# A change to a kernel

A Trainium2 kernel in raw Bass. Each change is traced through the code before it is run; then its result is given, and at the end why.

## The inputs

From the reference program:

~~~python
D_MODEL = 1024
BATCH = 1
SEQ = 512
DEPTH = 1
CHUNK = 64
N_META = 16
PAD = CHUNK - N_META
A_KDIM = 128
A_HEADS = D_MODEL // A_KDIM
A_FDIM = A_HEADS * A_KDIM
A_WIDTH = D_MODEL // 2
A_VDIM = A_WIDTH // A_HEADS
POOL_WINDOWS = (2, 4, 8, 16)
B_GROUPS = 4
B_WIDTH = D_MODEL // 2
B_GDIM = B_WIDTH // B_GROUPS
N_BRANCH = 2
SPLITS = (A_FDIM, 2 * A_FDIM, 2 * A_FDIM + A_WIDTH, 2 * A_FDIM + 2 * A_WIDTH,
          2 * A_FDIM + 2 * A_WIDTH + B_WIDTH, 2 * A_FDIM + 2 * A_WIDTH + B_WIDTH + D_MODEL)
IN_COLS = 2 * A_FDIM + 2 * A_WIDTH + B_WIDTH + N_BRANCH * D_MODEL
D_FF = ((8 * D_MODEL // 3 + 127) // 128) * 128
CONV_W = 3
EPS = 1e-6
DEPTH_2 = 2
HEAD_DIM = 64
N_Q_HEADS = 12
N_KV_HEADS_A = 4
N_MEM_HEADS = 4
N_MEM = 256
MIX_WIDTH = (N_Q_HEADS + N_MEM_HEADS) * HEAD_DIM
W_IN_A = (N_Q_HEADS + 2 * N_KV_HEADS_A + N_MEM_HEADS) * HEAD_DIM
W_IN_B = (3 * N_Q_HEADS + N_MEM_HEADS) * HEAD_DIM
WINDOW = 128
BLOCK = 128
GRID_W = 64
NA_ROWS_MAX = 8
NA_COLS = 16
def setup_inputs(seed=0):
    out = dict(first_inputs(seed))
    for name, value in second_inputs(seed + 1).items():
        if name != "x":
            out[name + "_2"] = value
    return out
def setup_inputs(seed=0):
    import zlib
    import numpy as np
    out = dict(_drawn_inputs(seed))
    spreads = {}
    factors = {'b_f': 8.0,
     'head_norm_g': 2.733,
     'conv_b': 8.0,
     'norm_mix_2': 6.479,
     'norm_ffn_2': 2.726,
     'norm_mem_2': 8.0,
     'norm_final_2': 2.875,
     'sink_a_2': 4.831}
    for name, (base, spread) in spreads.items():
        noise = np.random.default_rng([zlib.crc32(name.encode()), seed]).standard_normal(out[name].shape)
        drawn = base * np.exp(spread * noise) if base else spread * noise
        out[name] = __import__('jax').numpy.asarray(drawn.astype(out[name].dtype))
    for name, factor in factors.items():
        out[name] = (out[name] * factor).astype(out[name].dtype)
    return out
~~~

## The kernel

This version passes the check below. Parts that the changes do not touch are left out, as marked.

~~~python
from contextlib import ExitStack
import concourse.bass as bass
from concourse import mybir
from concourse.alu_op_type import AluOpType as ALU
ACT = mybir.ActivationFunctionType
AX = mybir.AxisListType
F32 = mybir.dt.float32
F32R = mybir.dt.float32r
U8 = mybir.dt.uint8
P = 128
D = 1024
KD = D // P
SEQ = 512
META = 16
T1 = META + SEQ
# ... lines 16 to 18 left out
VD = 64
# ... lines 20 to 27 left out
HD = 64
QH = 12
KVA = 4
MH = 4
AH = QH + MH
NMEM = 256
GRID_R, GRID_C = 8, 64
BC = GRID_C // 4
NEG = -1e30
SLOT = FH * P
UNIT = KD * P
def columns():
    at, n = {}, 0
    for name, width in (("lb0", 8), ("lb1", 8), ("norm1", 8), ("b_f", 8), ("head_g", 4), ("pool_scale", 4),
                        ("norm2", 8), ("conv_w", 3 * FT), ("conv_b", FT), ("final_g", 8), ("mix_g", 16),
                        ("ffn_g", 16), ("mem_g", 8), ("out_g", 8), ("sink", QH)):
        at[name] = n
        n += width
    at["all"] = n
# ... lines 47 to 54 stand in the diff
    return at
def build(nc, t):
    pc, cc = columns(), constant_columns()
    ctx = ExitStack()
    with ctx:
        def sem(name):
            return ctx.enter_context(nc.semaphore(name))
        fixed = [(nc.sbuf_usable_end - nc.sbuf_bytes_remaining + 31) // 32 * 32]
        def sb(at, name, shape, dt=F32):
            size = 1 if dt == U8 else 4
            for n in shape[1:]:
                size *= n
            x = nc.alloc_sbuf_tensor_at(name, shape, dt, offset=at[0])
# ... lines 68 to 75 stand in the diff
        tiny = sb(fixed, "tiny", [P, 1])
        minus = sb(fixed, "minus", [P, 4])
        tails = [fixed[0] + 4 * SLOT * i + 4 * UNIT for i in (0, 1, 4, 5)]
        raw = [sb(fixed, f"raw{i}", [P, SLOT]) for i in range(2)]
        w_at = [fixed[0] + 4 * SLOT * i for i in range(2)]
        w_hi = [sb(fixed, f"w_hi{i}", [P, SLOT], F32R) for i in range(2)]
        w_lo = [sb(fixed, f"w_lo{i}", [P, SLOT], F32R) for i in range(2)]
        H = sb(fixed, "H", [P, KD, T1])
        z_hi = sb(fixed, "z_hi", [P, KD, T1], F32R)
        z_lo = sb(fixed, "z_lo", [P, KD, T1], F32R)
        region = fixed[0]
        at = [region]
# ... lines 88 to 95 left out
        at = [first_rows]
# ... lines 97 to 102 left out
        at = [scratch]
# ... lines 104 to 111 left out
        at = [scratch + 5 * 4 * T1]
# ... lines 113 to 115 left out
        at = [region + 2 * HEADS * 4 * T1]
        mix_hi = sb(at, "mix_hi", [P, KD, T1], F32R)
        mix_lo = sb(at, "mix_lo", [P, KD, T1], F32R)
        at = [region]
# ... lines 120 to 123 left out
        si = sb(at, "si", [P, T1])
        gv = sb(at, "gv", [P, T1])
        ffn_end = at[0]
# ... lines 127 to 132 stand in the diff
        memory_end = at[0]
# ... lines 134 to 141 stand in the diff
        neg_max = [sb(at, f"neg_max{i}", [P, 4]) for i in range(3)]
        row_sum = [sb(at, f"row_sum{i}", [P, 4]) for i in range(3)]
        sink_exp = [sb(at, f"sink_exp{i}", [P, 4]) for i in range(3)]
# ... lines 145 to 152 stand in the diff
        v_tok = sb(at, "v_tok", [P, 4, QH * HD])
        assert at[0] <= scratch
        scaled_heads = [sb([scratch + i * 4 * 2 * T1], f"scaled_heads{i}", [P, 2, SEQ]) for i in range(2)]
        att_scale = sig
        first_bias = sb([scratch], "bias0", [P, GRID_R * (48 + 32 + 32)])
        ls_first = sb([scratch + 2 * 4 * T1], "ls0", [P, 4, 3 * P])
        assert 4 * 4 * 3 * P <= 3 * 4 * T1
        ls_second = [sb([tails[b]], f"ls1_{b}", [P, 3 * P]) for b in range(4)]
        rpb_raw = [sb([w_at[i] + 4 * UNIT], f"rpb_raw{i}", [P, GRID_R, 48]) for i in range(2)] + [rpb_last]
        assert at[0] <= scratch
# ... lines 163 to 170 stand in the diff
        pin_hi, pin_lo = ([sb([region + slot * 4 * T1], f"pin_{kind}{g}", [P, T1], F32R) for g, slot in enumerate(slots)]
                          for kind, slots in (("hi", (1, 3, 6, 11)), ("lo", (2, 5, 7, 15))))
        at = [scratch]
# ... lines 174 to 178 left out
        X = [sb(at, f"X{i}", [P, T1]) for i in range(3)]
# ... lines 180 to 195 left out
        ident = con[:, cc["ident"]:cc["ident"] + P]
        ones = con[:, cc["ones"]:cc["ones"] + P]
        pair_ones = con[:, cc["pair_ones"]:cc["pair_ones"] + P]
        restart = con[:, cc["restart"]:cc["restart"] + T1]
        eps = con[:, cc["eps"]:cc["eps"] + 1]
# ... lines 201 to 217 left out
        used = sem("used")
# ... lines 219 to 237 left out
            def at(self, name, count):
                return self.sems[name], count + self.base[name]
        def rounds(prefix, *counts, start={}):
            sems = stage(prefix, *counts[0])
            base, out = {n: start.get(n, 0) for n in sems}, []
            for c in counts:
                out.append(Round(sems, dict(base)))
                for n in sems:
                    base[n] += c[n]
            return out
# ... lines 248 to 252 left out
        n2, norm_a0, norm_f0, norm_a1, norm_f1 = rounds("late", late_counts, twice, late_counts,
# ... lines 254 to 257 left out
        f1, *ffn2 = rounds("ffn", ffn_counts, {**ffn_counts, "conv": 0}, {**ffn_counts, "conv": 0})
        masks_ready = sem("masks_ready")
# ... lines 260 to 270 stand in the diff
        STREAM = [("qf", 16, UNIT), ("v", 4, UNIT), ("pinog", 8, UNIT), ("gates", 16, UNIT), ("branch", 8, UNIT),
                  ("out", 8, UNIT)]
# ... lines 273 to 277 left out
        for l in range(2):
            STREAM += [(f"qk{l}", (10, 14)[l], UNIT), (f"v{l}", (2, 8)[l], (UNIT, 2 * 384)[l]),
# ... lines 280 to 282 left out
        UNITS, WIDTHS = {}, []
        for name, count, width in STREAM:
# ... lines 285 to 305 left out
        def banks(i):
            return (ps[1][:, 1, :], ps[2][:, 0, :], ps[2][:, 1, :])[i % 3]
# ... lines 308 to 312 left out
        def first_scale(column, rows=P):
# ... lines 314 to 316 left out
        def ls(r, b):
            return (ls_first[:, b, :], ls_second[b][:, :], ls_third[:, b, :])[r]
        def memory_bank(m, c=0):
            i, b = (2, m % 4) if m % 4 < 2 else ((3, 1)[m // 4], c)
            return ps[i][:, b, 0:NMEM]
# ... lines 322 to 333 left out
        def last_bank(m, half=0):
# ... lines 335 to 342 left out
        def key_block(memory, b, j):
            return j if memory else max(b - 1, 0) + j
        def head_steps(eng, step, first=0):
# ... lines 346 to 375 left out
        def _(sp):
# ... lines 377 to 443 left out
            def bias_load(h, r):
                sp.wait_ge(*atts[1].at("bias", h - 2))
                for rq in range(GRID_R):
                    rows = slice(GRID_R - 1 - rq, 2 * GRID_R - 1 - rq)
# ... lines 448 to 450 left out
            for l in range(2):
# ... lines 452 to 455 left out
                for i in range(qkw // (2 * P)):
                    if l == 1 and 2 <= i < 5:
                        sp.wait_ge(used, n + 2)
# ... lines 459 to 483 left out
        def _(pool):
# ... lines 485 to 488 left out
            for name, count in ATT_START.items():
                pool.nop().then_inc(atts[0][name], count)
# ... lines 491 to 523 left out
            def head(h):
# ... lines 525 to 531 left out
            def low(src, hi, lo, done):
                pool.tensor_tensor(lo, src, hi.bitcast(F32), ALU.subtract).then_inc(done, 1)
# ... lines 534 to 545 left out
                        low(gv[:, 0:tokens], g_hi[:, j, 0:tokens], g_lo[:, j, 0:tokens], s["lo"])
                    with pool.Fori(0, FH) as j:
                        body(j)
# ... lines 549 to 559 stand in the diff
                            pool.wait_ge(*s.at("ls", 4 * h - 8))
                        pool.tensor_tensor(bias[l][r][:, 0:3 * P], att_con[:, 0:3 * P],
                                           con[:, bass.ds(cc["slopes"] + h, 1)].to_broadcast([P, 3 * P]),
                                           ALU.mult).then_inc(s["bias"], 1)
                    else:
                        pool.wait_ge(rpb_loaded[r], 128 * g + 128)
                        pool.wait_ge(*s.at("ls", 4 * h - 8))
                        at_ = 0
                        for v, (first, n) in enumerate(((1, 2), (0, 3), (0, 2))):
# ... lines 569 to 576 left out
                        x.then_inc(s["bias"], 1)
                biases(0, 0, 0)
                biases(1, 0, 1)
                pool.wait_ge(used, UNITS[f"out{l}"] + 2)
# ... lines 581 to 583 left out
            pool.wait_ge(last["rows"], KD - 1)
# ... lines 585 to 590 left out
        def _(act):
            def split_hi(n, s, width=UNIT):
                act.wait_ge(w_loaded[s], (n - s) * 8 + 16)
                act.wait_ge(used, n + 1)
                act.activation(w_hi[s][:, 0:width], raw[s][:, 0:width], ACT.Copy).then_inc(hi_done, 1)
# ... lines 596 to 622 left out
            act.activation(z_hi[:, :, 0:META], z_meta[:, :, :], ACT.Copy).then_inc(n1["hi"], 1)
# ... lines 624 to 638 left out
            def late_scale(s, tokens, into=row_scale):
                act.wait_ge(*s.at("wide", 1))
                act.activation(shaped(tokens, into), psv(tokens, 3), ACT.Copy).then_inc(s["copied"], 1)
            n = UNITS["qf"]
            def qf_step(h):
                split_hi(n + 2 * h + 2, 0)
                act.wait_ge(used, n + 2 * h + 3)
                act.activation(two(sig[:, :]), out528(0), ACT.Sigmoid).then_inc(qs["sig"], 1)
                split_hi(n + 2 * h + 3, 1)
                act.wait_ge(used, n + 2 * h + 4)
# ... lines 649 to 652 left out
            def logarithms(h):
                act.wait_ge(mx["scan"], h + 1)
                act.activation(lf[:, :], qf[:, 2 * h + 1, :], ACT.Ln, scale=lbc[:, 1, h:h + 1],
                               bias=lbc[:, 0, h:h + 1]).then_inc(mx["ln"], 1)
            def log_keys(h):
                act.wait_ge(mx["sub"], LEVELS * h)
                act.wait_ge(mx["k"], h + 1)
                act.activation(B[:, :], kk[:, :], ACT.Ln, bias=tiny[:, :]).then_inc(mx["log_k"], 1)
# ... lines 661 to 704 left out
            def head(h):
# ... lines 706 to 734 left out
                act.activation(kdt[:, 1:, :], chunked(ps[2][:, 1, P:], 3), ACT.Copy).then_inc(mx["kdt"], 1)
# ... lines 736 to 738 left out
                act.wait_ge(used, n + 2 * h + 4)
                act.activation(two(gates[:, HEADS + h, :]), out528(1), ACT.Copy).then_inc(ps_free[1], 1)
                if h + 1 < HEADS:
                    split_hi(n + 2 * h + 3, 1)
            def taken(p):
                act.wait_ge(mx["o"], 2 * p + 3)
                act.activation(qf[:, 4 * p, META:], ps[3][:, 0, :], ACT.Copy).then_inc(mx["o_read"], 1)
                act.activation(qf[:, 4 * p, 0:META], ps[3][:, 1, 96:96 + META], ACT.Copy).then_inc(mx["o_read"], 1)
# ... lines 747 to 749 left out
            def inverse(p, i):
                act.wait_ge(oas["sum"], p + 1)
# ... lines 752 to 754 left out
                act.activation(qf[:, 4 * p + 2, :], qf[:, 4 * p + 2, :], ACT.Exp, scale=-0.5).then_inc(oas["inv"], 1)
# ... lines 756 to 758 left out
            for p in range(3):
                act.wait_ge(oas["z"], p + 1)
                act.activation(z_hi[:, p, :], qf[:, 4 * p, :], ACT.Copy).then_inc(oas["hi"], 1)
# ... lines 762 to 766 left out
            act.activation(z_hi[:, 3, :], qf[:, 12, :], ACT.Copy).then_inc(oas["hi"], 1)
            n = UNITS["branch"]
            for i in range(4):
                for s in range(2):
# ... lines 771 to 776 left out
                    act.activation(mix_hi[:, m, :], zt[s][:, :], ACT.Copy).then_inc(brs["hi"], 1)
            def residual_squares(name, tokens, sems, g=None, g2=None, order=None):
                n, freed = UNITS[name], FREED[name]
                def one(m, s, width):
                    if sems:
                        act.wait_ge(ps_free[s], freed[s] + 2 + m // 2)
                        hi, x, square = z_hi[:, m, 0:tokens], h_tile(tokens, m), sq[s][:, 0:tokens]
                        if order:
# ... lines 785 to 787 left out
                            act.activation(blocked(z), x, ACT.Identity, scale=g(m)).then_inc(sems["z"], 1)
                            act.wait_ge(*sems.at("z", m + 1))
                            act.activation(hi, z, ACT.Copy).then_inc(sems["z_hi"], 1)
                        elif g:
                            act.activation(hi, x, ACT.Identity, scale=g(m)).then_inc(sems["z_hi"], 1)
# ... lines 793 to 822 left out
            def merged_squares():
                n, freed, sums = UNITS["down_b"], FREED["down_b"], norm_a0
                for u, (kind, m) in enumerate(MERGED):
                    act.wait_ge(used, n + u + 3)
                    split_hi(n + u + 2, (n + u) % 2, WIDTHS[n + u + 2])
                    if kind == "down":
# ... lines 829 to 831 left out
                        act.activation(z_hi[:, m, 0:SEQ], x, ACT.Identity, scale=lbc[:, 4, m:m + 1])\
# ... lines 833 to 835 left out
                        act.activation(sq[i][:, 0:SEQ], x, ACT.Square).then_inc(sums["sq"], 1)
                        act.activation((ur, vr)[i][:, 0:SEQ], x, ACT.Square, scale=vec("final_g", m))\
# ... lines 838 to 846 stand in the diff
                    elif m == 6 and kind == "mem":
                        act.wait_ge(*sums.at("inv", 9))
                        act.activation(stat[:, 7, 0:4], stat[:, 6, 0:4], ACT.Sqrt).then_inc(sums["root"], 1)
            def last_squares():
                n, freed = UNITS["down1_b"], FREED["down1_b"]
                def rows(m):
                    act.wait_ge(last["turned"], m + 1)
                    act.activation(out_rows[:, :, m * P:(m + 1) * P],
                                   last_bank(m).rearrange("p (c f) -> p c f", c=CHUNKS), ACT.Copy)\
                       .then_inc(last["rows"], 1)
# ... lines 857 to 872 left out
                for half in range(2):
# ... lines 874 to 882 left out
                    for i in range(2):
                        c = 2 * half + i
                        act.activation(out_rows[:, c, DONE:], last_bank(KD - 1, half)[:, i * P:(i + 1) * P],
                                       ACT.Identity, scale=last_scale(c)).then_inc(last["out_act"], 1)
            def ffn(tag, tokens, s, norm, own, before=None, between=None, **scales):
                for b, half in enumerate("ab"):
# ... lines 889 to 892 left out
                    def body(j, width, first=False):
# ... lines 894 to 907 left out
                        act.activation(g_hi[:, j, 0:tokens], gv[:, 0:tokens], ACT.Copy).then_inc(s["hi"], 1)
# ... lines 909 to 919 left out
                    elif b and tag == "":
# ... lines 921 to 925 left out
            def layer(l):
                n, freed = UNITS[f"qk{l}"], FREED[f"qk{l}"]
# ... lines 928 to 941 stand in the diff
                    split_hi(n + m + 2, half, WIDTHS[n + m + 2])
                    if m == 0 and l == 1:
                        late_scale(norm_a[l], SEQ, att_scale)
                    elif m == 0:
# ... lines 946 to 964 stand in the diff
                    for c in range(2):
                        x = act.activation(v_tok[:, c, half * width:(half + 1) * width],
                                           v_bank(l, half, c)[:, 0:width], ACT.Identity, scale=token_scale(l, c))
                    x.then_inc(atts[l]["va"], 1)
                def exps(h, r, memory, blocks):
                    for b in blocks:
                        lo, width = span(memory, b)
                        act.activation(ls(r, b)[:, lo:lo + width], ls(r, b)[:, lo:lo + width], ACT.Exp,
                                       bias=neg_max[r][:, b:b + 1], accum_out=row_sum[r][:, b:b + 1])\
                           .then_inc(s["exp"], 1)
                def copy(h, memory, b):
# ... lines 976 to 978 left out
                    act.activation(pts[b % 2][:, 0:width], ps[3][:, b % 2, 0:width], ACT.Copy).then_inc(s["pa"], 1)
                def step(h, r, n_, g):
                    mid, back = 1 <= n_ <= AH, 2 <= n_ < AH + 2
                    memory = n_ - 1 >= QH
                    if back:
                        copy(h - 2, n_ - 2 >= QH, 0)
                    if mid:
                        act.wait_ge(*s.at("neg", h))
                        if l == 0 and not memory:
                            act.activation(sink_exp[(r + 2) % 3][:, :], neg_max[(r + 2) % 3][:, :], ACT.Exp,
                                           bias=vec("sink", h - 1))
# ... lines 990 to 1006 left out
                for k in range(KD):
                    act.wait_ge(*s.at("turned", k + 1))
                    act.activation(mix_hi[:, k, 0:SEQ], turn_bank(k), ACT.Copy).then_inc(s["hi"], 1)
# ... lines 1010 to 1017 left out
        def _(dve):
            def split_lo(n, s, width=UNIT):
                dve.wait_ge(hi_done, n + 1)
                dve.tensor_tensor(w_lo[s][:, 0:width], raw[s][:, 0:width], w_hi[s][:, 0:width].bitcast(F32),
                                  ALU.subtract).then_inc(lo_done, 1)
# ... lines 1023 to 1054 left out
            dve.tensor_tensor(z_meta[:, :, :], z_meta[:, :, :],
                              par[:, pc["norm1"]:pc["norm1"] + KD].rearrange("p (k o) -> p k o", o=1)
                                 .to_broadcast([P, KD, META]), ALU.mult).then_inc(n1["meta_z"], 1)
# ... lines 1058 to 1124 left out
            def keys(h):
# ... lines 1126 to 1201 left out
            def head(h):
# ... lines 1203 to 1207 left out
                def take(h, l):
# ... lines 1209 to 1212 left out
                    taken = sc[:, :].rearrange("p (c n s h) -> p c n s h", c=4, s=2, h=w)[:, :, :, 1, :]
# ... lines 1214 to 1371 left out
            def merged_residual():
# ... lines 1373 to 1391 left out
                for u, (kind, m) in enumerate(MERGED):
# ... lines 1393 to 1408 left out
                    elif m % 4 == 3:
                        dve.wait_ge(used, n + u + 3)
                        l, bank = m // 4, (3, 1)[m // 4]
# ... lines 1412 to 1416 left out
            def last_residual():
# ... lines 1418 to 1428 left out
                for half in range(2):
                    c, lo = 2 * half, half * HALF_SEQ
                    tile = H[:, KD - 1, META + lo:META + lo + HALF_SEQ]
                    dve.wait_ge(used, n + KD + 2 + half)
# ... lines 1433 to 1439 left out
                    dve.wait_ge(last["sum"], half + 1)
# ... lines 1441 to 1452 left out
                    dve.wait_ge(last["rows"], KD - 1)
                    dve.tensor_scalar(out_rows[:, c, 0:DONE], out_rows[:, c, 0:DONE], last_scale(c), 1.0,
                                      ALU.mult, ALU.mult).then_inc(last["out_dve"], 1)
            def ffn(tag, tokens, s, norm, own, before=None, between=None, **scales):
                for b, half in enumerate("ab"):
# ... lines 1458 to 1461 left out
                    def body(j, width, first=False):
# ... lines 1463 to 1469 left out
                        dve.wait_ge(used, n + 2 * j + 3)
# ... lines 1471 to 1494 left out
                        dve.wait_ge(used, n + 2 * j + 4)
# ... lines 1496 to 1521 left out
            def layer(l):
                s = atts[l]
                n, freed = UNITS[f"qk{l}"], FREED[f"qk{l}"]
                first_key, keys = 6, (2, 6)[l]
# ... lines 1526 to 1545 stand in the diff
                    dve.tensor_tensor(lo, tile, hi.bitcast(F32), ALU.subtract).then_inc(s["q_lo"], 1)
                pairs = (5, 7)[l]
                if l:
# ... lines 1549 to 1555 stand in the diff
                        dve.wait_ge(*norm_a[l].at("copied", 1))
# ... lines 1557 to 1562 stand in the diff
                    for c in range(2, 4):
                        x = dve.tensor_scalar(v_tok[:, c, half * width:(half + 1) * width],
                                              v_bank(l, half, c)[:, 0:width], token_scale(l, c), 1.0,
                                              ALU.mult, ALU.mult)
                    x.then_inc(s["vd"], 1)
                if l == 0:
                    dve.wait_ge(att_loaded, 16)
                def scored(h, b):
                    dve.wait_ge(*s.at("s", 4 * h + (b + 1)))
                def biased(h, r, b):
                    lo, width = span(False, b)
                    at_ = (0, 2 * P, 2 * P, 5 * P)[b] if l else lo
# ... lines 1575 to 1587 stand in the diff
                    dve.wait_ge(*s.at("y", 4 * h + (b - 1)))
                    dve.tensor_copy(pts[1][:, 0:width], ps[3][:, 1, 0:width]).then_inc(s["pd"], 1)
                def negated(h, r):
                    if l == 0:
                        dve.scalar_tensor_tensor(neg_max[r][:, :], row_max[r][:, :], vec("sink", h), minus[:, :],
                                                 ALU.max, ALU.mult).then_inc(s["neg"], 1)
                    else:
                        dve.scalar_tensor_tensor(neg_max[r][:, :], row_max[r][:, :], -2.0, row_max[r][:, :],
# ... lines 1596 to 1602 stand in the diff
                    if 3 in blocks:
                        dve.wait_ge(*s.at("ls", 4 * h + 4))
                        negated(h, h)
                def step(h, r, n_, g):
# ... lines 1607 to 1617 stand in the diff
                            dve.tensor_tensor(row_sum[rb][:, :], row_sum[rb][:, :], sink_exp[rb][:, :], ALU.add)\
# ... lines 1619 to 1657 stand in the diff
                            dve.scalar_tensor_tensor(neg_max[r][:, :], row_max[r][:, :], -2.0, row_max[r][:, :],
                                                     ALU.mult, ALU.add).then_inc(s["neg"], 1)
                for half in range((1, 2)[l]):
                    count, width = ((2, KVA * HD), (4, 384))[l]
                    final = half == (0, 1)[l]
                    for i in range(count):
                        m = count * half + i
                        if final:
                            first = 8 * i // count
# ... lines 1667 to 1671 left out
                for k in range(KD):
                    dve.wait_ge(*s.at("hi", k + 1))
                    dve.tensor_tensor(mix_lo[:, k, 0:SEQ], turn_bank(k), mix_hi[:, k, 0:SEQ].bitcast(F32),
                                      ALU.subtract).then_inc(s["lo"], 1)
# ... lines 1676 to 1683 left out
        def _(pe):
# ... lines 1685 to 1700 left out
            def gemm(name, tokens, count, hi, lo, kt=KD, tile_ready=None, outs_of=None, after_unit=None, in_unit=None):
                n, freed = UNITS[name], FREED[name]
                def pair(i, tile_ready):
                    for s in range(2):
# ... lines 1705 to 1724 left out
                        x.then_inc(used, 1)
# ... lines 1726 to 1836 left out
            def scores(h, tt, x, l=None):
# ... lines 1838 to 1841 left out
                bank = ps[2][:, tt % 2, :]
# ... lines 1843 to 1845 left out
                for c in range(CHUNKS):
                    lo = META + c * P
                    if x is None:
                        out, queries = bank[:, c * P:(c + 1) * P], rhs[:, lo:lo + P]
                    else:
                        out = bank[:, c * P // 2:(c + 1) * P // 2].rearrange("p (n h) -> p n h", h=2 ** l)
                        queries = right_halves(rhs[:, lo:lo + P], l)
# ... lines 1853 to 1875 left out
            def outputs(h):
# ... lines 1877 to 1879 left out
                rows = slice(h % 2 * VD, (h % 2 + 1) * VD)
# ... lines 1881 to 1991 left out
            def last_gemm(tile_ready):
# ... lines 1993 to 2009 left out
                for m in range(KD - 1):
# ... lines 2011 to 2027 left out
                    x.then_inc(used, 1)
                pe.wait_ge(ps_free[1], freed[1] + 4)
                pe.wait_ge(lo_done, n + KD + 2)
                for half in range(2):
# ... lines 2032 to 2041 left out
                    x.then_inc(used, 1)
                sums(1)
                turn(KD - 1, 1, 2)
            def merged_gemm(tile_ready):
# ... lines 2046 to 2063 left out
                def keys(u, m):
                    s, outs = (n + u) % 2, [(memory_bank(m), 0, NMEM)]
                    pe.wait_ge(mem_keys, 2 * (m // 4))
# ... lines 2067 to 2073 left out
                def values(u, m):
# ... lines 2075 to 2078 left out
                    for kk_ in range(4):
# ... lines 2080 to 2085 left out
                        if (m, kk_) == (6, 1):
# ... lines 2087 to 2091 left out
                            y.then_inc(norm_a0["sum"], 1)
# ... lines 2093 to 2096 left out
                for u, (kind, m) in enumerate(MERGED):
# ... lines 2098 to 2103 left out
                    x.then_inc(used, 1)
# ... lines 2105 to 2112 left out
            def layer(l):
                if l == 0:
                    def first_ready(k):
# ... lines 2116 to 2118 left out
                        elif k == 7:
# ... lines 2120 to 2124 left out
                n, freed, s = UNITS[f"v{l}"], FREED[f"out{l}"], atts[l]
                count, kt, width = ((2, 4, KVA * HD), (4, 2, 384))[l]
                def scores(h, r, n_, b, kv):
# ... lines 2128 to 2142 stand in the diff
                        pe.wait_ge(*s.at("va", 1))
                        pe.wait_ge(*s.at("vd", 1))
                    if l == 0 or half:
# ... lines 2146 to 2148 left out
                    for i in range(count):
                        pe.wait_ge(lo_done, n + count * half + i + 3)
                        for kk_ in range(kt):
# ... lines 2152 to 2159 left out
                            if final:
                                h, block = divmod(kt * i + kk_, 4)
                                if k == 0:
                                    pe.wait_ge(*s.at("q_lo", (8, 12)[l]))
                                pe.wait_ge(*s.at("ls", 4 * h + (block - 2)))
                                scores(h, h, h, block, (0, h)[l])
                        x.then_inc(used, 1)
                def turn(h, r, memory, b):
                    _, width = span(memory, b)
                    lo = span(memory, b)[0]
                    pe.wait_ge(*s.at("exp", 4 * h + (b + 1)))
# ... lines 2171 to 2189 left out
                def step(h, r, n_, g):
                    front, back = n_ < AH, 2 <= n_ < AH + 2
                    kv, back_kv, last_kv = (h, h - 2, h - 3) if l else (g, g - 1 if r < 2 else g, g - 1)
                    rb, memory = (r + 1) % 3, n_ - 2 >= QH
                    if n_ == 2:
                        pe.wait_ge(*s.at("va", (1, 2)[l]))
                        pe.wait_ge(*s.at("vd", (1, 2)[l]))
                    for b in range(4):
                        if front:
                            pe.wait_ge(*s.at("ls", 4 * h + (b - 2)))
                        if back:
                            turn(h - 2, rb, memory, b)
                        if front:
                            scores(h, r, n_, b, kv)
                        if b == 0 and n_ >= 3:
# ... lines 2205 to 2212 stand in the diff
                    if k == 7:
                        pe.wait_ge(*s.at("lo", 1))
                    for c in range(4):
                        x = pe.transpose(turn_bank(k)[:, c * P:(c + 1) * P],
                                         y_heads[:, 2 * k, c * P:(c + 1) * P], ident)
# ... lines 2218 to 2222 left out
def constants():
    import numpy as np
    cc = constant_columns()
# ... lines 2226 to 2229 left out
    restart = np.ones(T1)
# ... lines 2231 to 2298 left out
~~~

## The check

Each version is built for the chip and then run in the instruction-level simulator with its race detector on. The run must end, and the outputs must be finite and agree with the reference within bounds. A version can fail by a data race, a semaphore race, a deadlock, NaN or inf, wrong values, a read of memory that it has not written, or a refusal by the build. The simulator fills memory that was never written with NaN and refuses most reads of bytes that still belong to an earlier tile.

## Change 1, to the kernel above

~~~diff
--- before.py
+++ after.py
@@ -47,8 +47,8 @@
     return at
 def constant_columns():
     at, n = {}, 0
-    for name, width in (("ident", P), ("ones", P), ("pair_ones", P), ("restart", T1), ("first_counts", 64),
-                        ("eps", 1), ("slopes", QH)):
+    for name, width in (("ident", P), ("ones", P), ("eps", 1), ("slopes", QH), ("pair_ones", P), ("restart", T1),
+                        ("first_counts", 64)):
         at[name] = n
         n += width
     at["all"] = n
@@ -68,8 +68,10 @@
             at[0] += (size + 31) // 32 * 32
             return x
         par = sb(fixed, "par", [P, pc["all"]])
+        early_con = (fixed[0] + 4 * cc["pair_ones"] + 31) // 32 * 32
         con = sb(fixed, "con", [P, cc["all"]])
         masks = sb(fixed, "masks", [P, LEVELS, P], U8)
+        assert early_con + 4 * GRID_R * (48 + 32 + 32) <= fixed[0]
         lbc = sb(fixed, "lbc", [P, 5, KD])
         stat = sb(fixed, "stat", [P, 13, 6])
         carrier = sb(fixed, "carrier", [P, 1])
@@ -127,6 +129,10 @@
         mem_rows = sb(at, "mem_rows", [P, 2, D])
         mem_square = sb(at, "mem_square", [P, D])
         mem_stat = sb(at, "mem_stat", [P, 3, 2])
+        k_lo_unused = region + 4 * SEQ * (AH + QH + KVA)
+        at = [k_lo_unused]
+        mk_raw = sb(at, "mk_raw", [P, 2 * MH, NMEM])
+        spare_bias = at[0]
         mz_hi = sb(at, "mz_hi", [P, KD, NMEM], F32R)
         mz_lo = sb(at, "mz_lo", [P, KD, NMEM], F32R)
         ur, vr = cv[0], cv[1]
@@ -134,8 +140,8 @@
         assert at[0] <= scratch
         out_rows = sb([ffn_end], "out_rows", [P, CHUNKS, D])
         at = [scratch + 5 * 4 * T1]
-        mk_at = at[0]
-        mk = sb(at, "mk", [P, 2 * MH, NMEM])
+        mk_hi = sb(at, "mk_hi", [P, MH, NMEM], F32R)
+        mk_lo = sb(at, "mk_lo", [P, MH, NMEM], F32R)
         mv = sb(at, "mv", [P, 2 * 2, NMEM])
         att_con = sb(at, "att_con", [P, 3 * P + 3 * 48])
         row_max = [sb(at, f"row_max{i}", [P, 4]) for i in range(3)]
@@ -145,8 +151,7 @@
         rsum = [sb(at, f"rsum{i}", [P, 4]) for i in range(3)]
         rpb_last = sb(at, "rpb_raw2", [P, GRID_R, 48])
         at = [region]
-        q_pair = sb(at, "q_pair", [P, QH, SEQ], F32R)
-        q_mem = sb(at, "q_mem", [P, MH, SEQ])
+        q_pair = sb(at, "q_pair", [P, AH, SEQ], F32R)
         y_heads = sb([region], "y_heads", [P, AH, SEQ])
         k_hi = sb(at, "k_hi", [P, QH, SEQ], F32R)
         k_lo = sb(at, "k_lo", [P, QH, SEQ], F32R)
@@ -163,8 +168,7 @@
         at = [fixed[0] - 2 * 4 * KD * T1]
         ls_third = sb(at, "ls2", [P, 4, 3 * P])
         last_bias = sb(at, "bias2", [P, GRID_R * (48 + 32 + 32)])
-        k_lo_unused = region + 4 * SEQ * (AH + QH + KVA)
-        bias = [(first_bias, sb([(k_lo_unused, mk_at)[l]], f"bias1_{l}", [P, GRID_R * (48 + 32 + 32)]), last_bias)
+        bias = [(first_bias, sb([(spare_bias, early_con)[l]], f"bias1_{l}", [P, GRID_R * (48 + 32 + 32)]), last_bias)
                 for l in range(2)]
         pts = [sb(at, f"pts{i}", [P, 3 * P]) for i in range(2)]
         assert at[0] <= fixed[0]
@@ -260,11 +264,11 @@
         mem_loaded, mem_step, mem_turned = sem("mem_loaded"), sem("mem_step"), sem("mem_turned")
         mem_hi, mem_lo = sem("mem_hi"), sem("mem_lo")
         mem_keys, mem_values = sem("mem_keys"), sem("mem_values")
-        att_counts = {"zero": 1, "scaled": 10, "q_hi": 8, "q_lo": 8, "va": 1, "vd": 1, "s": 4 * AH, "ls": 4 * AH, "max": 4 * MH, "neg": AH, "exp": 4 * AH, "t": 4 * AH,
+        att_counts = {"mk_hi": 1, "mk_lo": 1, "scaled": 10, "q_hi": 10, "q_lo": 10, "va": 1, "vd": 1, "s": 4 * AH, "ls": 4 * AH, "neg": AH, "exp": 4 * AH, "t": 4 * AH,
                       "pa": 3 * AH, "pd": AH, "y": 4 * AH, "sum": QH, "inv": AH, "out": AH, "bias": QH,
                       "turned": KD, "hi": KD, "lo": KD}
         ATT_START = {"s": 12, "ls": 12, "t": 12, "pa": 1, "pd": 1, "y": 2, "out": 3, "bias": 3}
-        atts = rounds("att", att_counts, {**att_counts, "sum": 0, "scaled": 14, "q_hi": 12, "q_lo": 12, "va": 2, "vd": 2}, start=ATT_START)
+        atts = rounds("att", att_counts, {**att_counts, "sum": 0, "scaled": 14, "q_hi": 14, "q_lo": 14, "va": 2, "vd": 2}, start=ATT_START)
         last = stage("last", "sq", "acc", "z", "turned", "rows", "add", "sum", "root", "inv", "out_dve", "out_pool", "out_act")
         rpb_loaded = [sem(f"rpb_loaded{i}") for i in range(3)]
         att_loaded, out_sent = sem("att_loaded"), sem("out_sent")
@@ -549,11 +553,8 @@
             ffn_low(f1, SEQ)
             for l in range(2):
                 s = atts[l]
-                pool.wait_ge(used, UNITS[f"qk{l}"] + 2)
-                pool.memset(q_mem[HD:, :, :], 0.0).then_inc(s["zero"], 1)
-                pool.wait_ge(*s.at("zero", 1))
                 pool.wait_ge(att_loaded, 16)
-                pool.wait_ge(*s.at("q_lo", (8, 12)[l]))
+                pool.wait_ge(*s.at("q_lo", (9, 13)[l]))
                 def biases(h, g, r):
                     if l == 0:
                         if h >= 3:
@@ -838,9 +839,10 @@
                            .then_inc(sums["sq"], 1)
                     elif m % 4 < 2:
                         head = MH * (m // 4) + 2 * (m % 4)
-                        act.activation(mk[:, head, :], memory_bank(m), ACT.Copy)
-                        for j in range(2):
-                            x = act.activation(mk[j * HD:(j + 1) * HD, head + 1, :], memory_bank(m)[HD:, :], ACT.Copy)
+                        for i in range(2):
+                            for j in range(2):
+                                x = act.activation(mk_raw[j * HD:(j + 1) * HD, head + i, :],
+                                                   memory_bank(m)[i * HD:(i + 1) * HD, :], ACT.Copy)
                         x.then_inc(mem_keys, 1)
                     if m == 5 and kind == "mem":
                         late_root(sums, SEQ)
@@ -928,14 +930,15 @@
                 queries, keys, s = 6, (2, 6)[l], atts[l]
                 def rounded_heads(m):
                     act.wait_ge(*s.at("scaled", m + 1))
-                    if m < queries:
-                        hi, tile = q_pair[0:HD, 2 * m:2 * m + 2, :], scaled_heads[m % 2][0:HD, :, :]
+                    if m < queries or m >= queries + keys:
+                        head = 2 * m if m < queries else 2 * (m - keys)
+                        hi, tile = q_pair[0:HD, head:head + 2, :], scaled_heads[m % 2][0:HD, :, :]
                     else:
                         hi, tile = k_hi[:, 2 * (m - queries):2 * (m - queries) + 2, :], scaled_heads[m % 2][:, :, :]
                     act.activation(hi, tile, ACT.Copy).then_inc(s["q_hi"], 1)
                 for m in range(queries + keys + 2):
                     half = m % 2
-                    if 1 <= m <= queries + keys:
+                    if m:
                         rounded_heads(m - 1)
                     if m == 0 and l == 1:
                         late_root(norm_a[l], SEQ)
@@ -946,19 +949,20 @@
                         act.wait_ge(*norm_a0.at("wide", 2))
                         act.activation(att_scale[:, 0:SEQ], ps[3][:, 1, :], ACT.Copy).then_inc(norm_a0["copied"], 1)
                     act.wait_ge(used, n + m + 3)
-                    if 2 <= m < queries + keys:
+                    if m >= 2:
                         act.wait_ge(*s.at("q_lo", m - 1))
                     for j in range(2):
                         heads = ps[half][j * HD:(j + 1) * HD, 0:1, :]
-                        if m < queries:
-                            x = act.activation(scaled_heads[half][0:HD, j:j + 1, :], heads, ACT.Copy, scale=HD ** -0.5)
-                        elif m < queries + keys:
+                        if queries <= m < queries + keys:
                             for rows in (slice(0, HD), slice(HD, P)):
                                 x = act.activation(scaled_heads[half][rows, j:j + 1, :], heads, ACT.Copy)
                         else:
-                            head = 2 * (m - queries - keys) + j
-                            x = act.activation(q_mem[0:HD, head:head + 1, :], heads, ACT.Copy, scale=HD ** -0.5)
+                            x = act.activation(scaled_heads[half][0:HD, j:j + 1, :], heads, ACT.Copy, scale=HD ** -0.5)
                     x.then_inc(ps_free[half], 1)
+                    if m == 3:
+                        act.wait_ge(mem_keys, 4)
+                        act.activation(mk_hi[:, :, :], mk_raw[:, MH * l:MH * l + MH, :], ACT.Copy).then_inc(s["mk_hi"], 1)
+                rounded_heads(queries + keys + 1)
                 n = UNITS[f"v{l}"]
                 def values_taken(half, count, width):
                     act.wait_ge(used, n + count * (half + 1) + 2)
@@ -1526,20 +1530,16 @@
                 def scaled(m):
                     s_, pair = m % 2, m // 2
                     dve.wait_ge(ps_free[s_], freed[s_] + 2 + pair)
-                    if m < first_key:
-                        tiles, rows = scaled_heads[s_][0:HD, :, :], HD
-                    elif m < first_key + keys:
-                        tiles, rows = scaled_heads[s_][:, :, :], P
-                    else:
-                        head = 2 * (m - first_key - keys)
-                        tiles, rows = q_mem[0:HD, head:head + 2, :], HD
+                    rows = P if first_key <= m < first_key + keys else HD
+                    tiles = scaled_heads[s_][0:rows, :, :]
                     dve.tensor_tensor(tiles, tiles, att_scale[0:rows, 0:SEQ].rearrange("p (o n) -> p o n", o=1)
                                       .to_broadcast([rows, 2, SEQ]), ALU.mult).then_inc(s["scaled"], 1)
                 def rest_heads(m):
                     dve.wait_ge(*s.at("q_hi", m + 1))
-                    if m < first_key:
-                        tile, hi = scaled_heads[m % 2][0:HD, :, :], q_pair[0:HD, 2 * m:2 * m + 2, :]
-                        lo = q_pair[HD:, 2 * m:2 * m + 2, :]
+                    if m < first_key or m >= first_key + keys:
+                        head = 2 * m if m < first_key else 2 * (m - keys)
+                        tile, hi = scaled_heads[m % 2][0:HD, :, :], q_pair[0:HD, head:head + 2, :]
+                        lo = q_pair[HD:, head:head + 2, :]
                     else:
                         tile, hi = scaled_heads[m % 2][:, :, :], k_hi[:, 2 * (m - first_key):2 * (m - first_key) + 2, :]
                         lo = k_lo[:, 2 * (m - first_key):2 * (m - first_key) + 2, :]
@@ -1549,7 +1549,7 @@
                     late_mean(norm_a[l], SEQ)
                     late_inverse(norm_a[l], SEQ)
                 for m in range(2 * pairs):
-                    if 1 <= m <= first_key + keys:
+                    if m:
                         rest_heads(m - 1)
                     split_lo(n + m + 2, m % 2, WIDTHS[n + m + 2])
                     if m == 0:
@@ -1557,6 +1557,11 @@
                     scaled(m)
                     if l == 0 and m < KD:
                         final_scaled(m)
+                    if m == 4:
+                        dve.wait_ge(*s.at("mk_hi", 1))
+                        dve.tensor_tensor(mk_lo[:, :, :], mk_raw[:, MH * l:MH * l + MH, :], mk_hi[:, :, :].bitcast(F32),
+                                          ALU.subtract).then_inc(s["mk_lo"], 1)
+                rest_heads(2 * pairs - 1)
                 n = UNITS[f"v{l}"]
                 def values_taken(half, count, width):
                     dve.wait_ge(used, n + count * (half + 1) + 2)
@@ -1575,13 +1580,13 @@
                     dve.tensor_tensor_reduce(ls(r, b)[:, lo:lo + width], banks(r + b)[:, 0:width],
                                              bias[l][r][:, at_:at_ + width], 1.0, 3 * NEG, ALU.add, ALU.max,
                                              row_max[r][:, b:b + 1]).then_inc(s["ls"], 1)
-                def taken(h, r, b):
-                    dve.wait_ge(*s.at("s", 4 * h + (b + 1)))
-                    dve.tensor_copy(ls(r, b)[:, 0:NMEM], banks(r + b)[:, 0:NMEM]).then_inc(s["ls"], 1)
                 def largest(h, r, b):
-                    dve.wait_ge(*s.at("ls", 4 * h + (b + 1)))
-                    dve.tensor_reduce(row_max[r][:, b:b + 1], ls(r, b)[:, 0:NMEM], AX.X, ALU.max)\
-                       .then_inc(s["max"], 1)
+                    def pairs_of(x):
+                        return x.rearrange("p (j k) -> p j k", j=2)
+                    dve.tensor_tensor_reduce(pairs_of(ls(r, b)[:, 0:NMEM]), pairs_of(banks(r + b)[:, 0:NMEM]),
+                                             ones.rearrange("p (o k) -> p o k", o=1).to_broadcast([P, 2, P]),
+                                             1.0, 3 * NEG, ALU.mult, ALU.max, row_max[r][:, b:b + 1])\
+                       .then_inc(s["ls"], 1)
                 def copy(h, memory, b):
                     _, width = span(memory, b)
                     dve.wait_ge(*s.at("t", 4 * h + (b + 1)))
@@ -1596,7 +1601,7 @@
                                                  ALU.mult, ALU.add).then_inc(s["neg"], 1)
                 def front_blocks(h, blocks):
                     dve.wait_ge(*s.at("bias", h + 1))
-                    dve.wait_ge(*s.at("scaled", 2 * pairs))
+                    dve.wait_ge(*s.at("q_lo", 2 * pairs))
                     for b in blocks:
                         scored(h, b)
                         biased(h, h, b)
@@ -1607,11 +1612,12 @@
                     banded, front, back, done = n_ < QH, n_ < AH, 2 <= n_ < AH + 2, n_ >= 3
                     back_memory = n_ - 2 >= QH
                     rb = (r + 1) % 3
+                    summed = biased if banded else largest
                     if front:
                         dve.wait_ge(*s.at("t", 4 * h - 8))
                         if banded:
                             dve.wait_ge(*s.at("bias", h + 1))
-                            scored(h, 0)
+                        scored(h, 0)
                     if back:
                         dve.wait_ge(*s.at("exp", 4 * h - 4))
                         if l == 0 and not back_memory:
@@ -1619,39 +1625,26 @@
                                .then_inc(s["sum"], 1)
                             dve.wait_ge(*s.at("sum", h - 1))
                         dve.reciprocal(rsum[rb][:, :], row_sum[rb][:, :]).then_inc(s["inv"], 1)
-                    if banded:
-                        biased(h, r, 0)
+                    if front:
+                        summed(h, r, 0)
                         scored(h, 1)
-                    elif front:
-                        taken(h, r, 0)
-                        taken(h, r, 1)
                     if done:
                         dve.wait_ge(*s.at("inv", h - 2))
                         dve.wait_ge(*s.at("y", 4 * h - 8))
                         dve.tensor_tensor(y_slot(h - 3), chunked(y_bank(r), 4),
                                           rsum[r][:, :].rearrange("p (c o) -> p c o", o=1)
                                                        .to_broadcast([P, 4, HD]), ALU.mult).then_inc(s["out"], 1)
-                    if banded:
-                        biased(h, r, 1)
+                    if front:
+                        summed(h, r, 1)
                         scored(h, 2)
                         dve.memset(carrier[:, :], 0.0)
-                        biased(h, r, 2)
+                        summed(h, r, 2)
                         scored(h, 3)
-                    elif front:
-                        largest(h, r, 0)
-                        taken(h, r, 2)
-                        largest(h, r, 1)
-                        taken(h, r, 3)
-                        largest(h, r, 2)
                     if back:
                         copy(h - 2, back_memory, 3)
-                    if banded:
-                        biased(h, r, 3)
+                    if front:
+                        summed(h, r, 3)
                         dve.wait_ge(*s.at("ls", 4 * h + 4))
-                    elif front:
-                        largest(h, r, 3)
-                        dve.wait_ge(*s.at("max", 4 * (n_ - QH) + 4))
-                    if front:
                         if banded:
                             negated(h, r)
                         else:
@@ -2128,15 +2121,12 @@
                     memory = n_ >= QH
                     _, width = span(memory, b)
                     bank = banks(r + b)[:, 0:width]
-                    if memory:
-                        x = pe.matmul(bank, q_mem[:, n_ - QH, b * P:(b + 1) * P], mk[:, MH * l + n_ - QH, :],
-                                      start=True, stop=True)
-                    else:
-                        lo = key_block(False, b, 0) * P
-                        for keys, first in ((k_hi, True), (k_lo, False)):
-                            x = pe.matmul(bank, q_pair[:, n_, b * P:(b + 1) * P], keys[:, kv, lo:lo + width],
-                                          start=first, stop=not first)
-                    x.then_inc(s["s"], 1)
+                    lo = key_block(memory, b, 0) * P
+                    hi, rest_ = (mk_hi, mk_lo) if memory else (k_hi, k_lo)
+                    head = n_ - QH if memory else kv
+                    pe.matmul(bank, q_pair[:, n_, b * P:(b + 1) * P], hi[:, head, lo:lo + width], start=True, stop=False)
+                    pe.matmul(bank, q_pair[:, n_, b * P:(b + 1) * P], rest_[:, head, lo:lo + width],
+                              start=False, stop=True).then_inc(s["s"], 1)
                 for half in range((1, 2)[l]):
                     final = half == (0, 1)[l]
                     if l and half:
@@ -2205,8 +2195,8 @@
                             values(h - 3, r, n_ - 3 >= QH, 3, last_kv, n_ - 3)
                         elif b and back:
                             values(h - 2, rb, memory, b - 1, back_kv, n_ - 2)
-                pe.wait_ge(*s.at("scaled", (10, 14)[l]))
-                pe.wait_ge(*s.at("zero", 1))
+                pe.wait_ge(*s.at("q_lo", (10, 14)[l]))
+                pe.wait_ge(*s.at("mk_lo", 1))
                 head_steps(pe, step, 2)
                 pe.wait_ge(*s.at("out", AH))
                 for k in range(KD):
~~~

### Trace

1. Hunks in order.
- `constant_columns`: `eps` and `slopes` move ahead of `pair_ones`, `restart`, `first_counts`.
- `early_con` names the bytes of `con` from `pair_ones` on, plus `masks`, with an assert.
- `mk_raw` is placed at `k_lo_unused`. `spare_bias` and `mz_hi`/`mz_lo` follow it.
- `mk` becomes `mk_hi` and `mk_lo`, `[P, 4, 256]` F32R.
- `q_pair` grows to AH heads and `q_mem` goes.
- `bias[l][1]` moves to `spare_bias` or `early_con`.
- Semaphores: `zero` and `max` go, `mk_hi` and `mk_lo` come, and `q_hi`/`q_lo` become 10 and 14.
- Pool: the memset goes, and the `q_lo` wait is (9, 13).
- ScalarE: four copies per key unit into `mk_raw`, memory queries through `scaled_heads`, and the `mk_hi` rounding at m == 3.
- VectorE: `scaled` and `rest_heads` cover all pairs, `mk_lo` comes at m == 4, and `largest` replaces `taken` plus reduce.
- TensorE: memory scores are two matmuls, with new waits.

2. Space for `early_con`. Columns are ident 0, ones 128, eps 256, slopes 257..268, pair_ones 269, restart 397, first_counts 925, total 989. With an aligned `fixed[0]`, `early_con` is base + 1088 (1076 rounded up). The bias tile has 8*112 = 896 floats, 3584 bytes, so it ends at 4672. `con` pads to 3968 and `masks` adds 128*LEVELS. Six levels already give 4736. LEVELS is left out; halving 128 rows suggests 7. `slopes` ends at byte 1076, below 1088, so `ones`, `eps`, `slopes` and `ident` survive.

3. Does anyone read `pair_ones`, `restart`, `first_counts` or `masks` once layer 1 writes there? The names visible in second-block code are `ident` and `ones`. `restart` and `masks` belong to the scans of the first block. Some uses are left out, as are the load of `con` and the filler in `constants()`, which starts from `cc = constant_columns()`. Nothing printed reads those bytes late.

4. Offsets in the region. `q_pair` takes 16*2048 = 32768, the same bytes as the old 12 + 4 heads. `k_hi` ends at 57344 and `k_lo` at 81920. `v_tok` takes 12288 and ends at 94208. `k_lo_unused` is 2048*32 = 65536. `mk_raw` (8192 bytes) is 65536..73728. `spare_bias` is 73728..77312 and `mz_lo` ends at 90112, below `v_tok`'s end, which is asserted under `scratch`. In layer 0 `k_lo` uses 4 heads and ends at 65536 exactly, so it clears `mk_raw`.

5. Does `mk_raw` survive until layer 1 reads it? `mk_raw[:, 4:8]` is 69632..73728. `mix_lo` starts at 33792 + 16896 = 50688. Its k = 7 slice covers 65472..67520, which hits heads 0 and 1 only, and layer 0 converted those long before its transposes. `bias1_0` starts at 73728. The ffn between the layers uses bytes up to `ffn_end`. `g_hi` and `g_lo` should take 2*11*2112 = 46464, and `si` and `gv` add 4224. The lines with the rest are left out, but about 19 KB would have to hide there to reach 69632. The upper half survives as far as the printed lines show.

6. Does `mz_hi` at 73728 overlap live `mem_rows`? `mem_rows`, `mem_square` and `mem_stat` need 12320 bytes from `ffn_end`, so `ffn_end` up to 61408 is clear. That leaves about 10.7 KB for `cv` and its neighbours. The deciding lines are left out; two or three `cv` tiles fit. If `mem_square` reaches into `mk_raw`, the key copies still follow the matmuls that consumed the normalised rows.

7. In layer 1 `k_lo` covers `mk_raw`. Heads 4 and 5 are written by `rest_heads(8)` in trip m = 9, and heads 6 and 7 one trip later. VectorE reads `mk_raw` for `mk_lo` at m == 4, after waiting on `mk_hi`, which is ScalarE's completed read. The later overwrite is therefore behind both reads, and the `q_hi` and `q_lo` waits between trips order the completions.

8. Key copies. Unit m = 0 has head 0: i = 0 copies rows 0..63 to both halves of head 0, and i = 1 copies rows 64..127 to both halves of head 1. Units 1, 4 and 5 give heads 2, 4 and 6. `mem_keys` reaches 4, matching `act.wait_ge(mem_keys, 4)`. The increment sits on the last of four copies; the Trainium skill's PSUM page states that ScalarE's queue is strict FIFO. Starts 0 and 64 with PSUM input and SBUF output are forms the removed code had too.

9. Projection handshake, layer 0, m = 0..9. Trip 0 has no rounding. In trip 2 ScalarE runs `rounded_heads(1)` (scaled >= 2, from VectorE's trip 1), then waits `q_lo` >= 1, given by `rest_heads(0)` in VectorE's trip 1, which needs only `q_hi` >= 1 from ScalarE's trip 1. In trip 9 it waits `q_lo` >= 8, from VectorE's trip 8. After the loop ScalarE gives `q_hi` 10 and VectorE `q_lo` 10. Layer 1 gives 14 each. Trip 3's `mk_hi` follows `ps_free`, and VectorE takes it in trip 4. No cycle appears.

10. Reuse of `scaled_heads`. ScalarE's write in trip m needs `q_lo` >= m-1, meaning the subtract of m-2 is done; that subtract followed the rounding of m-2. `first_bias` shares `scratch` with tile 0, whose last pair is 8 or 12, so Pool's `q_lo` 9 or 13 is exact. `ls_first` at scratch + 4224 shares tile 1, last used by pair 9 or 13. VectorE now waits `q_lo` 10 or 14 in `front_blocks`, which closes that alias.

11. Head indices. Layer 0, m = 8: 2*(8-2) = 12; m = 9: 14. Layer 1, m = 12: 2*(12-6) = 12; m = 13: 14. TensorE reads `q_pair[:, n_]` with n_ 12..15. Rows hold (hi, lo) against duplicated keys, so two matmuls give (q_hi + q_lo)(k_hi + k_lo). Early banded scores need pairs up to keys only: q_lo 8 or 12 stands. Memory scores follow `q_lo` (10, 14) and `mk_lo` 1.

12. Matmul form: `key_block(True, b, 0)` is 0, width 256, `start=True` then `start=False` into one bank, both operands F32R, with the increment on the second. The group opens and closes before another starts.

13. `largest`: PSUM input times `ones`, viewed `[P, 2, 128]`, max into `row_max`. VectorE takes one PSUM input, which is legal. `ones` lies in the kept part of `con`; its fill lines are left out, and the name says 1.0. The initial 3*NEG is below any score. The writer of `ls` increments once per block, so the 4*AH count holds. `neg` waits `ls` 4h+4, covering all four maxima; the old `max` wait is no longer needed.

14. Order in memory steps now equals the banded order: `scored(h, b)`, sum, and `copy` before block 3. TensorE's `ls` 4h+(b-2) waits are met as in banded steps. For `rounds`, layer 1's `mk_hi` base is 1, so its wait is 2, reached by its single increment. Removed `zero` and `max` have no printed user left. Layer 1's write of `mk_hi` comes after layer 0's memory matmuls through the output and ffn chain.

15. `y_heads` shares `q_pair`; slot h-3 is written after `y` for that head, hence after its scores. Layout for heads 12..15 is as before.

16. Weighing: no fault follows from the printed lines. The riskiest new access is layer 1's `k_lo` overwriting `mk_raw`, closed for ScalarE's read by `dve.wait_ge(*s.at("mk_hi", 1))` at m == 4 ahead of `rest_heads(8)`, and for VectorE's own read by the `q_hi` wait in `rest_heads(8)`. What remains are unseen lines: late readers of `pair_ones` or `masks`, and the size of `ffn_end`. The forecast is a pass.

Verdict before the run: it passes the check (chance of passing: 80 in 100).

### Result

The version passed the check. It also gave the right result on a Trainium2 chip.

## Why change 1 passed

A near version failed with a data race:

~~~text
RaceCondition: Single-core race (core 0)
WRITE(ls0_134) without proper synchronization with prior op READ(scaled_heads1_132) which is DVE instruction #868, but this WRITE is only synchronized with DVE instructions through #867.
Prior Instruction I-5194 : DVE TensorTensor wait:S[att_q_hi]>=10 out=[dt.float32r@q_pair_126_set+531456:[[8192, 64], [1, 1024]]] in=[dt.float32@scaled_heads1_132_set:[[1024, 64], [1, 1024]], dt.float32@q_pair_126_set+7168:[[8192, 64], [1, 1024]]] op=AluOpType.subtract  update:S[att_q_lo]++1
[cut]
~~~

From that version to this one:

~~~diff
--- before.py
+++ after.py
@@ -1602,5 +1602,5 @@
                 def front_blocks(h, blocks):
                     dve.wait_ge(*s.at("bias", h + 1))
-                    dve.wait_ge(*s.at("scaled", 2 * pairs))
+                    dve.wait_ge(*s.at("q_lo", 2 * pairs))
                     for b in blocks:
                         scored(h, b)
~~~

The easiest place to break is the reuse of `scaled_heads[1]` by `ls_first`. Both start at `scratch + 2 * 4 * T1`. The memory queries used to be scaled in `q_mem`. They now go through `scaled_heads`, and their subtract comes last: `rest_heads(2 * pairs - 1)`, after `scaled(2 * pairs - 1)`. A count of `scaled` therefore no longer covers the last read of the tile. `dve.wait_ge(*s.at("q_lo", 2 * pairs))` does, because that subtract makes the increment.

The near version waited on `scaled` there. Its message names the pair: the subtract after `wait:S[att_q_hi]>=10`, which reads `scaled_heads1` and increments `att_q_lo`, and a write of `ls0` ordered only through DVE #867, one short of #868. Its second input at `q_pair` +7168 is 14 * 512, head 14, so this is `rest_heads(9)` of layer 0.

In the earlier kernel the same `scaled` wait was enough. Its last subtract stood in `rest_heads(7)`, before `scaled(8)`, so the full count of `scaled` already covered it.

The rule comes from the message: an overwrite on the same engine, here VectorE, needs a wait or an explicit drain that covers the earlier read. No chip run of the near version is shown.

The trace in hindsight. The forecast was right. Step 10 decided it: tile 1 is last used by pair 9 or 13, and VectorE waits for `q_lo` 10 or 14 in `front_blocks`, which "closes that alias". The near version fails at exactly that place. Step 16 ranked another access, the `k_lo` write over `mk_raw`, as the riskiest; its order also holds.

No step's conclusion is false, but step 3 misses a name: the printed Pool code for layer 0 also reads `slopes` from `con`, which step 2 rightly places in the kept part. Steps 2, 3, 5, 6 and 13 rested partly on left-out lines or guesses: LEVELS, late readers of `pair_ones` or `masks`, `ffn_end`, the fill of `ones`. The build settles that the assert on `early_con` holds, and the right results settle the contents of `ones`. The clean race run leaves no late reader or overlap that it could see.

To carry over. When more tiles are routed through a staging buffer whose bytes are later reused, find the new last reader of each buffer and check that a wait or an explicit drain ahead of the reuse covers that reader, even on the same engine.
